# A change to a kernel

A Trainium2 kernel in Tile. Each change is traced through the code before it is run; then its result is given, and at the end why.

## The inputs

From the reference program:

~~~python
D_MODEL = 1024
BATCH = 1
SEQ = 512
DEPTH = 2
GRID_W = 64
CTX_LEN = 256
N_MIXERS = 2
EXPAND = 2
E_WIDTH = EXPAND * D_MODEL
HEAD_K = 128
N_HEADS = E_WIDTH // HEAD_K
HEAD_V = E_WIDTH // N_HEADS
CHUNK = 16
CONV_W = 31
EPS = 1e-6
kernel_name = "hgrn2_conformer_hybrid_dit"
_first_inputs = setup_inputs
_narrow_inputs = setup_inputs
_drawn_inputs = setup_inputs
def setup_inputs(seed: int = 0) -> dict:
    key = jax.random.key(seed)
    ks = jax.random.split(key, 20)
    n_a = (DEPTH + 1) // 2
    n_b = DEPTH // 2
    f32 = jnp.float32
    def w(k, shape, fan_in):
        return jax.random.normal(k, shape, f32) * fan_in ** -0.5
    def small(k, shape, s=0.02):
        return jax.random.normal(k, shape, f32) * s
    return {
        "x": jax.random.normal(ks[0], (BATCH, SEQ, D_MODEL), f32),
        "c": jax.random.normal(ks[1], (BATCH, D_MODEL), f32),
        "ctx": jax.random.normal(ks[2], (BATCH, CTX_LEN, D_MODEL), f32),
        "c_ctx": jax.random.normal(ks[3], (D_MODEL,), f32),
        "norm_g": 1.0 + small(ks[4], (DEPTH, D_MODEL)),
        "ada_w": w(ks[5], (DEPTH, D_MODEL, 3 * D_MODEL), D_MODEL),
        "ada_b": small(ks[6], (DEPTH, 3 * D_MODEL)),
        "hgrn_w_in": w(ks[7], (n_a, D_MODEL, 5 * E_WIDTH), D_MODEL),
        "hgrn_lb_logits": small(ks[8], (2, n_a, E_WIDTH), 0.1),
        "hgrn_norm_g": 1.0 + small(ks[9], (n_a, HEAD_V)),
        "hgrn_w_out": w(ks[10], (n_a, E_WIDTH, D_MODEL), E_WIDTH),
        "conv_w_in": w(ks[11], (n_b, D_MODEL, 3 * E_WIDTH), D_MODEL),
        "conv_b_in": small(ks[12], (n_b, 3 * E_WIDTH)),
        "conv_dw": w(ks[13], (n_b, CONV_W, E_WIDTH), CONV_W),
        "conv_dw_b": small(ks[14], (n_b, E_WIDTH)),
        "conv_ln_g": 1.0 + small(ks[15], (n_b, E_WIDTH)),
        "conv_ln_b": small(ks[16], (n_b, E_WIDTH)),
        "conv_w_out": w(ks[17], (n_b, E_WIDTH, D_MODEL), E_WIDTH),
        "conv_b_out": small(ks[18], (n_b, D_MODEL)),
        "final_norm_g": 1.0 + small(ks[19], (D_MODEL,)),
    }
def setup_inputs(seed=0):
    import zlib
    import numpy as np
    out = dict(_first_inputs(seed))
    spreads = {}
    factors = {}
    for name, (base, spread) in spreads.items():
        noise = np.random.default_rng([zlib.crc32(name.encode()), seed]).standard_normal(out[name].shape)
        drawn = base * np.exp(spread * noise) if base else spread * noise
        out[name] = __import__('jax').numpy.asarray(drawn.astype(out[name].dtype))
    for name, factor in factors.items():
        out[name] = (out[name] * factor).astype(out[name].dtype)
    return out
def setup_inputs(seed=0):
    out = dict(_narrow_inputs(seed))
    wider = {'ctx': 8.81,
     'c_ctx': 9.73,
     'norm_g': 5.02,
     'hgrn_norm_g': 6.29,
     'conv_b_in': 10.69,
     'conv_dw_b': 8.26,
     'conv_ln_g': 9.41,
     'conv_ln_b': 11.87,
     'conv_b_out': 6.23,
     'final_norm_g': 3.16}
    for name, times in wider.items():
        mean = out[name].mean()
        out[name] = (mean + times * (out[name] - mean)).astype(out[name].dtype)
    return out
def setup_inputs(seed=0):
    import zlib
    import numpy as np
    out = dict(_drawn_inputs(seed))
    spreads = {}
    factors = {}
    for name, (base, spread) in spreads.items():
        noise = np.random.default_rng([zlib.crc32(name.encode()), seed]).standard_normal(out[name].shape)
        drawn = base * np.exp(spread * noise) if base else spread * noise
        out[name] = __import__('jax').numpy.asarray(drawn.astype(out[name].dtype))
    for name, factor in factors.items():
        out[name] = (out[name] * factor).astype(out[name].dtype)
    return out
~~~

## The kernel

This version passes the check below. Parts that the changes do not touch are left out, as marked.

~~~python
from contextlib import ExitStack
import numpy as np
import concourse.bass as bass
import concourse.tile as tile
from concourse import mybir
from concourse._compat import with_exitstack
F32 = mybir.dt.float32
F32R = mybir.dt.float32r
U8 = mybir.dt.uint8
AF = mybir.ActivationFunctionType
ALU = mybir.AluOpType
PSUM = bass.MemoryType.PSUM
P = 128
D = 1024
KD = D // P
L = 512
LC = 256
LT = L + LC
E2 = 2048
NH = 16
NB = L // P
CH = 16
NCH = L // CH
EPS = 1e-6
GRID = 64
ROWS = L // GRID
TAPS = 31
NDFT = 79
NR = 1 + 3 * ((NDFT - 1) // 2)
EMAX = 2.0 ** 60
ZMIN = -41.0
ADA_F32 = 3
C_RESET = 0
C_PRE = C_RESET + L
C_SUF = C_PRE + 256
C_IDN = C_SUF + 256
C_MASK = C_IDN + P
C_FWD = C_MASK + 5 * P
C_INV = C_FWD + P
C_TAP = C_INV + GRID
C_END = C_TAP + P
def cut(ap, offset, dims):
    return bass.AP(tensor=ap.tensor, offset=ap.offset + offset, ap=[ap.ap[0]] + [list(d) for d in dims])
@with_exitstack
def hybrid_kernel(ctx: ExitStack, tc: tile.TileContext, xT, ctxT, cvec, consts, norm_g, ada_b, ada_a, ada_c,
                  lb_logits, w_in, w_v, hnorm_g, w_out, c_in, c_bab, c_gate, c_dw, c_cols, c_out, c_outb, out):
    nc = tc.nc
    mm = nc.tensor.matmul
    act = nc.scalar.activation
    V = nc.vector
    G = nc.gpsimd
    nc.scalar.add_instruction(mybir.InstLoadActFuncSet(name=f"I-{nc.next_id()}", act_func_set_id=6, ins=[], outs=[], engine=mybir.EngineType.Activation))
    cpool = ctx.enter_context(tc.tile_pool(name="cpool", bufs=1))
    wpool = ctx.enter_context(tc.tile_pool(name="wpool", bufs=3))
    l0 = ExitStack()
    ps_p = l0.enter_context(tc.tile_pool(name="ps_p", bufs=3, space=PSUM))
    ps_s = l0.enter_context(tc.tile_pool(name="ps_s", bufs=2, space=PSUM))
    ps_o = l0.enter_context(tc.tile_pool(name="ps_o", bufs=1, space=PSUM))
    ps_m = l0.enter_context(tc.tile_pool(name="ps_m", bufs=2, space=PSUM))
    p0 = l0.enter_context(tc.tile_pool(name="p0", bufs=1))
    x_sb = cpool.tile([P, KD, L], F32, name="x_sb")
    h_hi = cpool.tile([P, KD, L], F32R, name="h_hi")
    h_lo = cpool.tile([P, KD, L], F32R, name="h_lo")
    cv = cpool.tile([P, KD, 2], F32, name="cv")
# ... lines 65 to 67 left out
    kc = p0.tile([P, C_MASK], F32, name="kc")
# ... lines 69 to 73 left out
    ng = cpool.tile([P, 2, KD], F32, name="ng")
    nc.gpsimd.dma_start(out=ng, in_=norm_g)
    ab = cpool.tile([P, 2, 24], F32, name="ab")
    nc.gpsimd.dma_start(out=ab, in_=ada_b)
    hng = cpool.tile([P, 1], F32, name="hng")
    lbl = cpool.tile([P, 2, NH], F32, name="lbl")
    ccols = cpool.tile([P, 5, NH], F32, name="ccols")
    outb = cpool.tile([P, 2, KD], F32, name="outb")
    ones = cpool.tile([P, P], F32, name="ones")
    V.memset(ones, 1.0)
    eps = cpool.tile([P, 1], F32, name="eps")
    V.memset(eps, EPS)
    zeros = cpool.tile([1, P], F32R, name="zeros")
    V.memset(zeros.bitcast(F32), 0.0)
    V.tensor_copy(out=zeros, in_=zeros.bitcast(F32))
    def sigmoid_of_exp(t, pool_min=True):
        (G if pool_min else V).tensor_scalar(out=t, in0=t, scalar1=EMAX, scalar2=None, op0=ALU.min)
        act(out=t, in_=t, func=AF.Ln, bias=1.0)
        act(out=t, in_=t, func=AF.Exp, scale=-1.0)
    sc = cpool.tile([P, KD, 2], F32, name="sc")
    act(out=sc, in_=cv, func=AF.Exp, scale=-1.0)
    sigmoid_of_exp(sc, False)
    V.tensor_tensor(out=sc, in0=sc, in1=cv, op=ALU.mult)
    sc4 = cpool.tile([P, KD, 4], F32R, name="sc4")
    V.tensor_copy(out=sc4[:, :, 0:2], in_=sc)
    V.tensor_tensor(out=sc4[:, :, 2:4], in0=sc, in1=sc4[:, :, 0:2].bitcast(F32), op=ALU.subtract)
    mod_s = cpool.tile([P, KD, 2], F32, name="mod_s")
    mod_g = cpool.tile([P, KD, 2], F32, name="mod_g")
    ab1 = cpool.tile([P, KD], F32, name="ab1")
    V.tensor_scalar(out=ab1, in0=ab[:, 0, KD:2 * KD], scalar1=1.0, scalar2=None, op0=ALU.add)
    def split(pool, raw, shape, name, lo_eng, tags, bufs):
        hi = pool.tile([P] + shape, F32R, name=f"{name}_hi", tag=tags[0], bufs=bufs)
        act(out=hi, in_=raw, func=AF.Copy)
        lo = pool.tile([P] + shape, F32R, name=f"{name}_lo", tag=tags[1], bufs=bufs)
        lo_eng.tensor_tensor(out=lo, in0=raw, in1=hi.bitcast(F32), op=ALU.subtract)
        return hi, lo
    def ada_start(jj, pool, sel):
        ps = ps_m.tile([P, 512], F32, name=f"adaps{jj}", tag="ms")
        for kk in range(4):
            raw = pool.tile([P, 2, 512], F32, name=f"ada{jj}_{kk}", tag="araw", bufs=6)
            nc.sync.dma_start(out=raw, in_=ada_a[jj, kk])
            if jj < ADA_F32:
                for k in range(2):
                    mm(ps[0:2], lhsT=sc[:, 2 * kk + k, :], rhs=raw[:, k, :], start=(kk == 0 and k == 0), stop=(kk == 3 and k == 1))
                continue
            hi, lo = split(pool, raw, [2, 512], f"ada{jj}_{kk}", V if kk % 2 else G, ("ahi", "alo"), 3)
            for k in range(2):
                mm(ps[0:4], lhsT=sc4[:, 2 * kk + k, :], rhs=hi[:, k, :], start=(kk == 0 and k == 0), stop=False)
            for k in range(2):
                mm(ps[0:2], lhsT=sc4[:, 2 * kk + k, 0:2], rhs=lo[:, k, :], start=False, stop=(kk == 3 and k == 1))
        n = 2 if jj < ADA_F32 else 4
        row = pool.tile([4, 512], F32, name=f"adarow{jj}", tag="adarow", bufs=2)
        V.tensor_copy(out=row[0:n], in_=ps[0:n])
        pt_ = ps_m.tile([P, 512], F32, name=f"adat{jj}", tag="ms")
# ... lines 128 to 134 left out
    adac = cpool.tile([P, 32], F32, name="adac")
    def ada_piece(src, col, psp=ps_m):
        raw = wpool.tile([P, KD, P], F32, name=f"adb{col}", tag="raw")
        nc.sync.dma_start(out=raw, in_=src)
        acc = wpool.tile([P, P], F32, name=f"adacc{col}", tag="adacc", bufs=2)
        V.tensor_scalar(out=acc, in0=raw[:, 0, :], scalar1=sc[:, 0, 0:1], scalar2=None, op0=ALU.mult)
        for k in range(1, KD):
            V.scalar_tensor_tensor(out=acc, in0=raw[:, k, :], scalar=sc[:, k, 0:1], in1=acc, op0=ALU.mult, op1=ALU.add)
        ps = psp.tile([P, 512], F32, name=f"adbps{col}", tag="ms")
        mm(ps[:, 0:1], lhsT=acc, rhs=ones[:, 0:1], start=True, stop=True)
        lay, c0 = (0, 16 + col) if col < 8 else (1, col - 8)
        V.tensor_tensor(out=adac[:, col:col + 1], in0=ps[:, 0:1], in1=ab[:, lay, c0:c0 + 1], op=ALU.add)
    def rms_rstd(src, T, pool, psp, name):
        acc = pool.tile([P, T], F32, name=f"{name}_acc", tag=f"acc{T}", bufs=1)
        for k in range(KD):
# ... lines 150 to 152 left out
            sq = pool.tile([P, T], F32, name=f"{name}_sq{k}", tag=f"sq{T}", bufs=2)
            act(out=sq, in_=src[k], func=AF.Square)
            V.tensor_tensor(out=acc, in0=acc, in1=sq, op=ALU.add)
        ps = psp.tile([P, 512], F32, name=f"{name}_ss", tag="ms")
        mm(ps[:, :T], lhsT=ones, rhs=acc, start=True, stop=True)
        act(out=acc, in_=ps[:, :T], func=AF.Ln, scale=1.0 / D, bias=eps)
        act(out=acc, in_=acc, func=AF.Exp, scale=-0.5)
        return acc
    def modulate(t, k, gcol, scol, hi, lo):
        act(out=hi[:, k, :], in_=t, func=AF.Identity, scale=gcol, bias=scol)
        V.tensor_scalar(out=t, in0=t, scalar1=gcol, scalar2=scol, op0=ALU.mult, op1=ALU.add)
        V.tensor_tensor(out=lo[:, k, :], in0=t, in1=hi[:, k, :].bitcast(F32), op=ALU.subtract)
    def wpiece(src, shape, name, lo_eng):
        raw = wpool.tile([P] + shape, F32, name=f"{name}_raw", tag="raw")
        nc.sync.dma_start(out=raw, in_=src)
        return split(wpool, raw, shape, name, lo_eng, ("whi", "wlo"), 3)
    with l0:
        hc_hi = p0.tile([P, KD, LC], F32R, name="hc_hi")
        hc_lo = p0.tile([P, KD, LC], F32R, name="hc_lo")
        masks = p0.tile([P, 5, P], U8, name="masks")
        a1s = [p0.tile([P, L], F32, name=f"a1_{i}") for i in range(2)]
        a2s = [p0.tile([P, L], F32, name=f"a2_{i}") for i in range(1)]
        for t in a1s + a2s:
            V.memset(t, 0.0)
        with tc.tile_pool(name="pinit", bufs=1) as pi:
            mk = pi.tile([P, 5, P], F32, name="mk")
            nc.gpsimd.dma_start(out=mk, in_=consts[:, C_MASK:C_FWD].rearrange("p (a b) -> p a b", a=5))
            V.tensor_copy(out=masks, in_=mk)
            sel = pi.tile([4, 2], F32, name="sel")
            V.tensor_tensor(out=sel, in0=ident[0:4, 0:2], in1=ident[0:4, 2:4], op=ALU.add)
            rs = rms_rstd([x_sb[:, k, :] for k in range(KD)], L, pi, ps_m, "rx")
            wfirst, early, done = {}, [], {}
            for jj in range(4):
                ada_start(jj, pi, sel)
                if jj == 0:
                    c_sb = pi.tile([P, KD, LC], F32, name="c_sb")
                    for i in range(2):
                        nc.sync.dma_start(out=c_sb[:, 4 * i:4 * i + 4, :], in_=ctxT[:, 4 * i:4 * i + 4, :])
                    rc = rms_rstd([c_sb[:, k, :] for k in range(KD)], LC, pi, ps_m, "rc")
                else:
                    raw = pi.tile([P, KD, P], F32, name=f"wz0_{jj}_raw", tag="araw", bufs=6)
                    nc.sync.dma_start(out=raw, in_=w_in[2 + (jj - 1) % 2, 0, (jj - 1) // 2])
                    wfirst[jj - 1] = split(wpool, raw, [KD, P], f"wz0_{jj}", V, ("whi", "wlo"), 3)
                    early.append(ps_p.tile([P, 512], F32, name=f"pzs{jj}", tag="pj"))
                for k in (2 * jj, 2 * jj + 1):
                    t = pi.tile([P, L], F32, name=f"xn{k}", tag="nn", bufs=KD)
                    V.tensor_tensor(out=t, in0=x_sb[:, k, :], in1=rs, op=ALU.mult)
                    modulate(t, k, mod_g[:, k, 0:1], mod_s[:, k, 0:1], h_hi, h_lo)
                    G.tensor_tensor(out=c_sb[:, k, :], in0=c_sb[:, k, :], in1=rc, op=ALU.mult)
                    modulate(c_sb[:, k, :], k, mod_g[:, k, 1:2], mod_s[:, k, 1:2], hc_hi, hc_lo)
                for i, ps in enumerate(early):
                    hi, lo = wfirst[i]
                    for k in range(done.get(i, 0), 2 * jj + 2):
                        mm(ps, lhsT=hi[:, k, :], rhs=h_hi[:, k, :], start=(k == 0), stop=False)
                        mm(ps, lhsT=hi[:, k, :], rhs=h_lo[:, k, :], start=False, stop=False)
                        mm(ps, lhsT=lo[:, k, :], rhs=h_hi[:, k, :], start=False, stop=(k == KD - 1))
                    done[i] = 2 * jj + 2
            nc.sync.dma_start(out=hng, in_=hnorm_g)
# ... lines 211 to 213 left out
            lb = cpool.tile([P, 2, NH], F32, name="lb")
            lbe = cpool.tile([P, 2, NH], F32, name="lbe")
            V.tensor_tensor(out=lbe, in0=lbl, in1=lbl, op=ALU.subtract)
            act(out=lbe, in_=lbe, func=AF.Exp)
            V.reciprocal(out=lb, in_=lbe)
            V.tensor_tensor(out=lbe, in0=lbe, in1=lb, op=ALU.mult)
            V.tensor_tensor(out=lb, in0=lbe, in1=lbe, op=ALU.subtract)
            lb1 = cpool.tile([P, 2, NH], F32, name="lb1")
            V.tensor_scalar(out=lb1, in0=lb, scalar1=-1.0, scalar2=1.0, op0=ALU.mult, op1=ALU.add)
            lnl = cpool.tile([P, 2, NH], F32, name="lnl")
            V.tensor_scalar(out=lnl, in0=lb1, scalar1=1.0 / EMAX, scalar2=None, op0=ALU.max)
            act(out=lnl, in_=lnl, func=AF.Ln)
        pt = l0.enter_context(tc.tile_pool(name="pt", bufs=1))
        def proj(w, rhi, rlo, T, name):
            hi, lo = w
            ps = ps_p.tile([P, 512], F32, name=name, tag="pj")
            for k in range(KD):
                mm(ps[:, :T], lhsT=hi[:, k, :], rhs=rhi[:, k, :], start=(k == 0), stop=False)
                mm(ps[:, :T], lhsT=hi[:, k, :], rhs=rlo[:, k, :], start=False, stop=False)
            for k in range(KD):
                mm(ps[:, :T], lhsT=lo[:, k, :], rhs=rhi[:, k, :], start=False, stop=(k == KD - 1))
            return ps
        def proj_v(ws, lhi, llo, t, name):
            ps = ps_p.tile([P, 512], F32, name=name, tag="pj")
            c = slice(t * P, (t + 1) * P)
            for k in range(KD):
                hi, lo = ws[k // 4]
                mm(ps[:, :256], lhsT=lhi[:, k, c], rhs=hi[:, k % 4, :], start=(k == 0), stop=False)
                mm(ps[:, :256], lhsT=llo[:, k, c], rhs=hi[:, k % 4, :], start=False, stop=False)
            for k in range(KD):
                hi, lo = ws[k // 4]
                mm(ps[:, :256], lhsT=lhi[:, k, c], rhs=lo[:, k % 4, :], start=False, stop=(k == KD - 1))
            return ps
        def silu_of(ps, t, name):
            e = pt.tile([P, L], F32, name=f"{name}_e", tag="se", bufs=2)
            V.tensor_scalar(out=t, in0=ps, scalar1=ZMIN, scalar2=None, op0=ALU.max)
            act(out=e, in_=t, func=AF.Exp, scale=-1.0)
            act(out=e, in_=e, func=AF.Ln, bias=1.0)
            act(out=e, in_=e, func=AF.Exp, scale=-1.0)
            V.tensor_tensor(out=t, in0=t, in1=e, op=ALU.mult)
        og = {}
        def gla(h, j, sg, qs, v, gs):
            n = f"h{h}"
            sigmoid_of_exp(sg)
            gt = pt.tile([P, 2, LT], F32, name=f"{n}_gt", tag="gt", bufs=1)
            for d in range(2):
                act(out=gt[:, d, :], in_=sg[:, d, :], func=AF.Ln, scale=lb1[:, d, h:h + 1], bias=lb[:, d, h:h + 1])
            V.tensor_tensor_scan(out=gt[:, 0, 0:L], data0=reset, data1=gt[:, 0, 0:L], initial=0.0, op0=ALU.mult, op1=ALU.add)
            V.tensor_tensor_scan(out=gt[:, 1, 0:L][:, ::-1], data0=reset, data1=gt[:, 1, 0:L][:, ::-1], initial=0.0,
                                 op0=ALU.mult, op1=ALU.add)
            ec = pt.tile([P, 2, LC], F32, name=f"{n}_ec", tag="ec", bufs=1)
            G.memset(ec[:, 0, LC - 1:LC], 0.0)
            G.memset(ec[:, 1, 0:1], 0.0)
            cm1 = ones[:, 0:1]
            V.tensor_tensor_scan(out=ec[:, 0, 0:LC - 1][:, ::-1], data0=cm1.broadcast_to([P, LC - 1]),
                                 data1=gt[:, 0, L + 1:LT][:, ::-1], initial=0.0, op0=ALU.mult, op1=ALU.add)
            V.tensor_tensor_scan(out=ec[:, 1, 1:LC], data0=cm1.broadcast_to([P, LC - 1]), data1=gt[:, 1, L:LT - 1], initial=0.0,
                                 op0=ALU.mult, op1=ALU.add)
            for d in range(2):
                act(out=ec[:, d], in_=ec[:, d], func=AF.Exp, bias=lnl[:, d, h:h + 1])
            V.scalar_tensor_tensor(out=ec, in0=sg[:, :, L:LT], scalar=1.0, in1=ec, op0=ALU.subtract, op1=ALU.mult, reverse0=True)
            pst_ = ps_m.tile([P, 4, P], F32, name=f"{n}_ct", tag="ms")
            for d in range(2):
                for t in range(2):
                    mm(pst_[:, 2 * d + t, :], lhsT=ec[:, d, t * P:(t + 1) * P], rhs=ident, start=True, stop=True)
            act(out=ec, in_=cut(pst_, 0, [[LC, 2], [1, LC]]), func=AF.Copy)
            S = pt.tile([P, 2, NB, P], F32, name=f"{n}_S", tag="S", bufs=1)
            cj = slice(j * P, (j + 1) * P)
            for d in range(2):
                p_ = ps_m.tile([P, 512], F32, name=f"{n}_s0{d}", tag="ms")
                for t in range(2):
                    mm(p_[:, :P], lhsT=ec[:, d, t * P:(t + 1) * P], rhs=v[:, NB + t, cj], start=(t == 0), stop=(t == 1))
                act(out=S[:, d, 0 if d == 0 else NB - 1, :], in_=p_[:, :P], func=AF.Copy)
            g0 = gt[:, 0, :]
            tot = pt.tile([P, 258], F32, name=f"{n}_tot", tag="tot", bufs=1)
            G.memset(tot[:, 0:258:257], 0.0)
            ref = pt.tile([P, 2, 2, NCH], F32, name=f"{n}_ref", tag="ref", bufs=1)
            for d in range(2):
                te = cut(g0, d * LT + (CH - 1 if d == 0 else 0), [[0, 4], [CH, NCH]])
                V.tensor_copy(out=cut(tot, 1 + d * 128, [[NCH, 4], [1, NCH]]), in_=te)
            rr = cut(g0, CH // 2, [[LT - 1, 2], [CH, NCH]])
            te2 = cut(tot, 1, [[128, 2], [1, NCH]])
            G.tensor_tensor(out=ref[:, 1], in0=te2, in1=rr, op=ALU.subtract)
            pre = pt.tile([P, 2, 4, NCH], F32, name=f"{n}_pre", tag="pre", bufs=1)
            suf = pt.tile([P, 2, 4, NCH], F32, name=f"{n}_suf", tag="suf", bufs=1)
# ... lines 299 to 303 left out
            fac = pt.tile([P, 2, 2, 4, NCH], F32, name=f"{n}_fac", tag="fac", bufs=1)
            for d in range(2):
                a, b = (pre, suf) if d == 0 else (suf, pre)
                rd = cut(g0, d * (LT - 1) + CH // 2, [[0, 4], [CH, NCH]])
                gd = cut(ref, 64 + d * NCH, [[0, 4], [1, NCH]])
                G.tensor_tensor(out=fac[:, 0, d], in0=a[:, d], in1=rd, op=ALU.add)
                G.tensor_tensor(out=fac[:, 1, d], in0=b[:, d], in1=gd, op=ALU.add)
            act(out=fac, in_=fac, func=AF.Exp)
            dec = pt.tile([P, 2, NB], F32, name=f"{n}_dec", tag="dec", bufs=1)
            for d in range(2):
                o = d * 128 + (7 if d == 0 else 0)
                G.tensor_tensor(out=dec[:, d], in0=cut(fac, o + 3 * NCH, [[8, NB]]), in1=cut(fac, 256 + o, [[8, NB]]), op=ALU.mult)
            f16 = pt.tile([P, NCH], F32, name=f"{n}_f16", tag="f16", bufs=1)
            G.tensor_tensor(out=cut(f16, 0, [[2, 16]]), in0=cut(fac, 256, [[2, 16]]), in1=cut(fac, 1, [[2, 16]]), op=ALU.mult)
            G.tensor_tensor(out=cut(f16, 1, [[2, 16]]), in0=cut(fac, 256 + 128 + 1, [[2, 16]]), in1=cut(fac, 128, [[2, 16]]), op=ALU.mult)
            V.tensor_copy(out=ref[:, 0], in_=rr)
            gx = cut(g0, 0, [[LT, 2], [CH, NCH], [1, CH]])
            V.tensor_tensor(out=gx, in0=gx, in1=cut(ref, 0, [[NCH, 2], [1, NCH], [0, CH]]), op=ALU.subtract)
            df = gt[:, :, 0:L]
            qh = pt.tile([P, 2, L], F32, name=f"{n}_qh", tag="qh", bufs=1)
            kh = pt.tile([P, 2, L], F32, name=f"{n}_kh", tag="kh", bufs=1)
            act(out=qh, in_=df, func=AF.Exp)
            for d in range(2):
                act(out=kh[:, d], in_=df[:, d], func=AF.Exp, scale=-1.0, bias=lnl[:, d, h:h + 1])
            V.tensor_tensor(out=qh, in0=qh, in1=cut(qs, 0, [[0, 2], [1, L]]), op=ALU.mult)
            V.scalar_tensor_tensor(out=kh, in0=sg[:, :, 0:L], scalar=1.0, in1=kh, op0=ALU.subtract, op1=ALU.mult, reverse0=True)
            kb = pt.tile([P, 2, 3 * P], F32, name=f"{n}_kb", tag="kb", bufs=1)
            V.tensor_tensor(out=cut(kb, 0, [[3 * P, 2], [CH, 24], [1, CH]]), in0=cut(kh, 0, [[L + P, 2], [CH, 24], [1, CH]]),
                            in1=cut(fac, 256 + 3 * NCH, [[128 + 8, 2], [1, 24], [0, CH]]), op=ALU.mult)
            for d in range(2):
                p_ = ps_m.tile([P, 512], F32, name=f"{n}_kt{d}", tag="ms")
# ... lines 335 to 337 left out
                p2 = ps_m.tile([P, 512], F32, name=f"{n}_pp{d}", tag="ms")
# ... lines 339 to 341 left out
                for i in range(3):
                    if d == 0:
                        src, dst, pb, db = i, i + 1, i, i
                    else:
                        src, dst, pb, db = 3 - i, 2 - i, 2 - i, 3 - i
                    V.scalar_tensor_tensor(out=S[:, d, dst, :], in0=S[:, d, src, :], scalar=dec[:, d, db:db + 1],
                                           in1=kb[:, d, pb * P:(pb + 1) * P], op0=ALU.mult, op1=ALU.add)
            a1, a2 = a1s[h % 2], a2s[0]
            for lev in (2, 1, 0):
# ... lines 351 to 353 left out
                kl = pt.tile([P, L], F32, name=f"{n}_kl{lev}", tag="lk", bufs=2)
# ... lines 355 to 358 left out
                else:
                    ql = pt.tile([P, L], F32, name=f"{n}_ql{lev}", tag="lq", bufs=2)
# ... lines 361 to 368 left out
                p_ = ps_s.tile([P, 512], F32, name=f"{n}_sc{lev}", tag="sc")
                for b in range(NB):
                    bs = slice(b * P, (b + 1) * P)
                    if lev == 0:
                        qq = cut(qh, L + b * P, [[2 * CH, 4], [CH - L, 2], [1, CH]])
                    else:
                        qq = ql[:, bs]
                    mm(p_[:, bs], lhsT=kl[:, bs], rhs=qq, start=True, stop=True)
                V.copy_predicated(out=cut(a1, 0, [[P, NB], [1, P]]), mask=cut(masks, lev * P, [[0, NB], [1, P]]), data=cut(p_, 0, [[P, NB], [1, P]]))
            for d in range(2):
                p_ = ps_s.tile([P, 512], F32, name=f"{n}_dg{d}", tag="sc")
                for b in range(NB):
                    bs = slice(b * P, (b + 1) * P)
                    mm(p_[:, bs], lhsT=kh[:, d, bs], rhs=qh[:, d, bs], start=True, stop=True)
                if d == 0:
                    V.copy_predicated(out=cut(a1, 0, [[P, NB], [1, P]]), mask=cut(masks, 3 * P, [[0, NB], [1, P]]), data=cut(p_, 0, [[P, NB], [1, P]]))
                else:
                    V.copy_predicated(out=cut(a2, 0, [[P, NB], [1, P]]), mask=cut(masks, 4 * P, [[0, NB], [1, P]]), data=cut(p_, 0, [[P, NB], [1, P]]))
            A = pt.tile([P, L], F32, name=f"{n}_A", tag="lq", bufs=2)
            G.tensor_tensor(out=A, in0=a1, in1=a2, op=ALU.add)
            qv = cut(qh, 0, [[L, 2], [CH, NCH], [1, CH]])
            V.tensor_tensor(out=qv, in0=qv,
                            in1=cut(fac, 3 * NCH, [[128, 2], [1, NCH], [0, CH]]), op=ALU.mult)
            po = ps_o.tile([P, 512], F32, name=f"{n}_o", tag="o")
            mm(po, lhsT=zeros, rhs=h_hi[0:1, 0, :], start=True, stop=False)
            for b in range(NB):
                bs = slice(b * P, (b + 1) * P)
                mm(po[:, bs], lhsT=v[:, b, cj], rhs=A[:, bs], start=False, stop=False)
                for d in range(2):
                    mm(po[:, bs], lhsT=S[:, d, b, :], rhs=qh[:, d, bs], start=False, stop=(b == NB - 1 and d == 1))
            sq = pt.tile([P, L], F32, name=f"{n}_sq", tag="osq", bufs=1)
            act(out=sq, in_=po, func=AF.Square)
            pr = ps_m.tile([P, 512], F32, name=f"{n}_ms", tag="ms")
            mm(pr, lhsT=ones, rhs=sq, start=True, stop=True)
            act(out=sq, in_=pr, func=AF.Ln, scale=1.0 / P, bias=eps)
            act(out=sq, in_=sq, func=AF.Exp, scale=-0.5)
            V.tensor_tensor(out=sq, in0=sq, in1=po, op=ALU.mult)
            V.scalar_tensor_tensor(out=sq, in0=sq, scalar=hng, in1=gs, op0=ALU.mult, op1=ALU.mult)
            hi = pt.tile([P, L], F32R, name=f"{n}_oh", tag="oh", bufs=4)
            lo = pt.tile([P, L], F32R, name=f"{n}_ol", tag="ol", bufs=4)
            act(out=hi, in_=sq, func=AF.Copy)
            V.tensor_tensor(out=lo, in0=sq, in1=hi.bitcast(F32), op=ALU.subtract)
            og[h] = (hi, lo)
        def out_proj(hs):
            n = len(hs)
            for mq in range(4):
                hi, lo = wpiece(w_out[mq, :, hs[0]:hs[0] + n, :], [n, 256], f"wo{hs[0]}_{mq}", V)
                for mi in range(2):
                    m = mq * 2 + mi
                    c = slice(mi * P, (mi + 1) * P)
                    ps = ps_p.tile([P, 512], F32, name=f"op{hs[0]}_{m}", tag="pj")
                    for i, h in enumerate(hs):
                        mm(ps, lhsT=hi[:, i, c], rhs=og[h][0], start=(i == 0), stop=False)
                        mm(ps, lhsT=hi[:, i, c], rhs=og[h][1], start=False, stop=False)
                        mm(ps, lhsT=lo[:, i, c], rhs=og[h][0], start=False, stop=(i == n - 1))
                    V.scalar_tensor_tensor(out=x_sb[:, m, :], in0=ps, scalar=adac[:, m:m + 1], in1=x_sb[:, m, :], op0=ALU.mult,
                                           op1=ALU.add)
        for gi in range(8):
            sgs = [pt.tile([P, 2, LT], F32, name=f"sg{gi}_{j}", tag="sg", bufs=2) for j in range(2)]
            for j in range(2):
                for d in range(2):
                    if gi == 0 and 2 * j + d < 3:
                        w, ps = wfirst[2 * j + d], early[2 * j + d]
                    else:
                        w = wpiece(w_in[2 + d, gi, j], [KD, P], f"wz{gi}_{d}{j}", V)
                        ps = proj(w, h_hi, h_lo, L, f"pz{gi}_{d}{j}")
                    act(out=sgs[j][:, d, 0:L], in_=ps, func=AF.Exp, scale=-1.0)
                    ps = proj(w, hc_hi, hc_lo, LC, f"pc{gi}_{d}{j}")
                    act(out=sgs[j][:, d, L:LT], in_=ps[:, :LC], func=AF.Exp, scale=-1.0)
            qss = []
            for j in range(2):
                w = wpiece(w_in[0, gi, j], [KD, P], f"wq{gi}_{j}", V)
                ps = proj(w, h_hi, h_lo, L, f"pq{gi}_{j}")
                qs = pt.tile([P, L], F32, name=f"qs{gi}_{j}", tag="qs", bufs=2)
                silu_of(ps, qs, f"q{gi}_{j}")
                qss.append(qs)
            ws = [wpiece(w_v[gi, kh], [4, 256], f"wv{gi}_{kh}", V) for kh in range(2)]
            v = pt.tile([P, 6, 256], F32, name=f"v{gi}", tag="v", bufs=2)
            for t in range(6):
                if t < NB:
                    ps = proj_v(ws, h_hi, h_lo, t, f"pv{gi}_{t}")
                else:
                    ps = proj_v(ws, hc_hi, hc_lo, t - NB, f"pv{gi}_{t}")
                act(out=v[:, t, :], in_=ps[:, :256], func=AF.Copy)
            gss = []
            for j in range(2):
                w = wpiece(w_in[4, gi, j], [KD, P], f"wg{gi}_{j}", V)
                ps = proj(w, h_hi, h_lo, L, f"pg{gi}_{j}")
                gs = pt.tile([P, L], F32, name=f"gs{gi}_{j}", tag="gs", bufs=2)
                silu_of(ps, gs, f"g{gi}_{j}")
                gss.append(gs)
            if gi % 2 == 0 and gi:
                out_proj(list(range(2 * gi - 4, 2 * gi)))
            for j in range(2):
                gla(2 * gi + j, j, sgs[j], qss[j], v, gss[j])
            for col in range(*((0, 4, 8, 11, 14, 17, 20, 22, 24)[gi:gi + 2])):
                ada_piece(ada_c[col], col)
        out_proj([12, 13])
        out_proj([14, 15])
    with ExitStack() as l1:
        pa = l1.enter_context(tc.tile_pool(name="pa", bufs=4, space=PSUM))
        pf = l1.enter_context(tc.tile_pool(name="pf", bufs=2, space=PSUM))
        pm = l1.enter_context(tc.tile_pool(name="pm", bufs=2, space=PSUM))
        p1 = l1.enter_context(tc.tile_pool(name="p1", bufs=1))
        m1 = p1.tile([P, KD], F32, name="m1")
        V.tensor_scalar(out=m1, in0=adac[:, 16:24], scalar1=1.0, scalar2=None, op0=ALU.add)
        V.tensor_tensor(out=m1, in0=m1, in1=ng[:, 1, :], op=ALU.mult)
        with tc.tile_pool(name="pmod", bufs=1) as pd:
            xg = []
            for k in range(KD):
                t = pd.tile([P, L], F32, name=f"xg{k}", tag="nn", bufs=KD)
                act(out=t, in_=x_sb[:, k, :], func=AF.Copy, scale=m1[:, k:k + 1])
                xg.append(t)
            rs = rms_rstd([x_sb[:, k, :] for k in range(KD)], L, pd, pm, "r1")
            for k in range(KD):
                V.tensor_tensor(out=xg[k], in0=xg[k], in1=rs, op=ALU.mult)
                act(out=h_hi[:, k, :], in_=xg[k], func=AF.Identity, bias=adac[:, 8 + k:9 + k])
                V.scalar_tensor_tensor(out=h_lo[:, k, :], in0=xg[k], scalar=adac[:, 8 + k:9 + k], in1=h_hi[:, k, :].bitcast(F32),
                                       op0=ALU.add, op1=ALU.subtract)
        fraw = p1.tile([P, P], F32, name="fraw")
        nc.gpsimd.dma_start(out=fraw, in_=consts[:, C_FWD:C_INV])
        f_hi = p1.tile([P, P], F32R, name="f_hi")
        f_lo = p1.tile([P, P], F32R, name="f_lo")
        V.tensor_copy(out=f_hi, in_=fraw)
        V.tensor_tensor(out=f_lo, in0=fraw, in1=f_hi.bitcast(F32), op=ALU.subtract)
        inv = p1.tile([P, GRID], F32, name="inv")
        nc.gpsimd.dma_start(out=inv, in_=consts[:, C_INV:C_TAP])
        tap = p1.tile([P, P], F32, name="tap")
        nc.gpsimd.dma_start(out=tap, in_=consts[:, C_TAP:C_END])
        y = []
        s1 = p1.tile([P, L], F32, name="s1")
        with tc.tile_pool(name="pu", bufs=1) as pu:
            for g in range(4):
                bb = pu.tile([P, 2, 512], F32, name=f"bb{g}", tag="bb", bufs=1)
                nc.gpsimd.dma_start(out=bb, in_=c_bab[:, :, g * 512:(g + 1) * 512].partition_broadcast(P))
                dw = pu.tile([TAPS, 512], F32, name=f"dw{g}", tag="dw", bufs=1)
                nc.gpsimd.dma_start(out=dw, in_=c_dw[:, g * 512:(g + 1) * 512])
                wt = pu.tile([P, 512], F32, name=f"wt{g}", tag="wt", bufs=1)
                ps = pm.tile([P, 512], F32, name=f"wtp{g}", tag="ms")
                mm(ps[:NR], lhsT=tap[:TAPS, :NR], rhs=dw, start=True, stop=True)
                act(out=wt[:NR], in_=ps[:NR], func=AF.Copy)
                sgl = [pu.tile([P, 512], F32, name=f"sgl{g}_{t}", tag="sgl", bufs=4) for t in range(NB)]
                uh = [pu.tile([P, 512], F32R, name=f"uh{g}_{t}", tag="uh", bufs=4) for t in range(NB)]
                ul = [pu.tile([P, 512], F32R, name=f"ul{g}_{t}", tag="ul", bufs=4) for t in range(NB)]
                for part in (1, 0):
                    pss = [pa.tile([P, 512], F32, name=f"pa{part}_{g}_{t}", tag="pa") for t in range(NB)]
                    for kq in range(4):
                        hi, lo = wpiece(c_in[part, g, kq], [2, 512], f"ci{part}_{g}_{kq}", V if kq % 2 else G)
                        for t in range(NB):
                            c = slice(t * P, (t + 1) * P)
                            for k in range(2):
                                mm(pss[t], lhsT=h_hi[:, 2 * kq + k, c], rhs=hi[:, k, :], start=(kq == 0 and k == 0), stop=False)
                                mm(pss[t], lhsT=h_lo[:, 2 * kq + k, c], rhs=hi[:, k, :], start=False, stop=False)
                            for k in range(2):
                                mm(pss[t], lhsT=h_hi[:, 2 * kq + k, c], rhs=lo[:, k, :], start=False, stop=(kq == 3 and k == 1))
                    for t in range(NB):
                        if part == 1:
                            V.tensor_tensor(out=sgl[t], in0=pss[t], in1=bb[:, 1, :], op=ALU.add)
                            act(out=sgl[t], in_=sgl[t], func=AF.Sigmoid)
                        else:
                            ta = pu.tile([P, 512], F32, name=f"ta{g}_{t}", tag="ta", bufs=2)
# ... lines 530 to 533 left out
                pr = [pu.tile([P, 512], F32, name=f"pr{g}_{r}", tag="pr", bufs=8) for r in range(ROWS)]
                for r in range(ROWS):
                    ps = pf.tile([P, 512], F32, name=f"pf{g}_{r}", tag="pf")
# ... lines 537 to 541 left out
                for i in range(4):
                    ct = 4 * g + i
                    ps = pm.tile([P, 512], F32, name=f"pi{ct}", tag="ms")
                    for r in range(ROWS):
                        mm(ps[:, r * GRID:(r + 1) * GRID], lhsT=pr[r][:NR, i * P:(i + 1) * P], rhs=inv[:NR, :], start=True, stop=True)
                    y.append(p1.tile([P, L], F32, name=f"y{ct}", tag="y", bufs=NH))
                    act(out=y[ct], in_=ps, func=AF.Identity, bias=ccols[:, 0, ct:ct + 1])
                    if ct == 0:
                        V.tensor_copy(out=s1, in_=y[0])
                    else:
                        V.tensor_tensor(out=s1, in0=s1, in1=y[ct], op=ALU.add)
                ada_piece(ada_c[24 + 2 * g], 24 + 2 * g, pm)
                ada_piece(ada_c[25 + 2 * g], 25 + 2 * g, pm)
        pg = l1.enter_context(tc.tile_pool(name="pg", bufs=1))
        gb = pg.tile([P, KD], F32, name="gb")
        V.tensor_tensor(out=gb, in0=adac[:, 24:32], in1=outb[:, 0, :], op=ALU.mult)
        for m in range(KD):
            act(out=x_sb[:, m, :], in_=x_sb[:, m, :], func=AF.Identity, bias=gb[:, m:m + 1])
        ps = pm.tile([P, 512], F32, name="mean", tag="ms")
        mm(ps, lhsT=ones, rhs=s1, start=True, stop=True)
        mean = pg.tile([P, L], F32, name="mean_sb")
        act(out=mean, in_=ps, func=AF.Copy, scale=1.0 / E2)
        s2 = [pg.tile([P, L], F32, name=f"s2_{i}") for i in range(2)]
        for ct in range(NH):
# ... lines 566 to 569 left out
            else:
                sq = pg.tile([P, L], F32, name=f"sq{ct}", tag="lsq", bufs=4)
                act(out=sq, in_=y[ct], func=AF.Square)
                eng.tensor_tensor(out=acc, in0=acc, in1=sq, op=ALU.add)
        ps = pm.tile([P, 512], F32, name="var", tag="ms")
        mm(ps, lhsT=ones, rhs=s2[0], start=True, stop=False)
        mm(ps, lhsT=ones, rhs=s2[1], start=False, stop=True)
        rstd = pg.tile([P, L], F32, name="rstd")
        act(out=rstd, in_=ps, func=AF.Ln, scale=1.0 / E2, bias=eps)
        act(out=rstd, in_=rstd, func=AF.Exp, scale=-0.5)
        for ct in range(NH):
            V.tensor_tensor(out=y[ct], in0=y[ct], in1=rstd, op=ALU.mult)
            V.tensor_scalar(out=y[ct], in0=y[ct], scalar1=ccols[:, 2, ct:ct + 1], scalar2=ccols[:, 3, ct:ct + 1],
                            op0=ALU.mult, op1=ALU.add)
            s = pg.tile([P, L], F32, name=f"ys{ct}", tag="lsq", bufs=4)
# ... lines 585 to 587 left out
        for ct in range(NH):
            w = wpiece(c_gate[ct], [KD, P], f"cg{ct}", G)
            ps = pa.tile([P, 512], F32, name=f"pgt{ct}", tag="pa")
            for k in range(KD):
                mm(ps, lhsT=w[0][:, k, :], rhs=h_hi[:, k, :], start=(k == 0), stop=False)
                mm(ps, lhsT=w[0][:, k, :], rhs=h_lo[:, k, :], start=False, stop=False)
            for k in range(KD):
                mm(ps, lhsT=w[1][:, k, :], rhs=h_hi[:, k, :], start=False, stop=(k == KD - 1))
            gate = pg.tile([P, L], F32, name=f"gate{ct}", tag="gate", bufs=NH)
            act(out=gate, in_=ps, func=AF.Sigmoid, bias=ccols[:, 1, ct:ct + 1])
            V.scalar_tensor_tensor(out=gate, in0=ps, scalar=ccols[:, 1, ct:ct + 1], in1=gate, op0=ALU.add, op1=ALU.mult)
            V.tensor_tensor(out=gate, in0=gate, in1=y[ct], op=ALU.mult)
            zhi.append(p1.tile([P, L], F32R, name=f"zhi{ct}", tag="y", bufs=NH))
            act(out=zhi[ct], in_=gate, func=AF.Copy)
            zlo.append(pg.tile([P, L], F32R, name=f"zlo{ct}", tag="zlo", bufs=NH))
            V.tensor_tensor(out=zlo[ct], in0=gate, in1=zhi[ct].bitcast(F32), op=ALU.subtract)
        fs = pg.tile([P, L], F32, name="fs")
        for mq in range(4):
            ps2 = [pa.tile([P, 512], F32, name=f"cop{mq}_{mi}", tag="pa") for mi in range(2)]
            for kq in range(4):
                hi, lo = wpiece(c_out[mq, :, 4 * kq:4 * kq + 4, :], [4, 256], f"co{mq}_{kq}", V if kq % 2 else G)
                for mi in range(2):
                    c = slice(mi * P, (mi + 1) * P)
# ... lines 611 to 617 left out
            for mi in range(2):
# ... lines 619 to 623 left out
                else:
                    sq = pg.tile([P, L], F32, name=f"fsq{m}", tag="lsq", bufs=4)
                    act(out=sq, in_=x_sb[:, m, :], func=AF.Square)
                    if m < KD - 1:
                        V.tensor_tensor(out=fs, in0=fs, in1=sq, op=ALU.add)
                act(out=x_sb[:, m, :], in_=x_sb[:, m, :], func=AF.Copy, scale=outb[:, 1, m:m + 1])
        pss = pf.tile([P, 512], F32, name="fss", tag="pf")
        mm(pss, lhsT=ones, rhs=fs, start=True, stop=False)
        mm(pss, lhsT=ones, rhs=sq, start=False, stop=True)
        act(out=rstd, in_=pss, func=AF.Ln, scale=1.0 / D, bias=eps)
        act(out=rstd, in_=rstd, func=AF.Exp, scale=-0.5)
        for m in range(KD):
            (G if m % 3 == 2 else V).tensor_tensor(out=x_sb[:, m, :], in0=x_sb[:, m, :], in1=rstd, op=ALU.mult)
            nc.sync.dma_start(out=out[:, m, :], in_=x_sb[:, m, :])
def _constants():
# ... lines 639 to 658 left out
    B = np.concatenate([np.ones((1, GRID)), ur + ui, ur, ui])
    A = np.concatenate([np.ones((1, TAPS)), wr, wi - wr, wr + wi])
    cr, ci = 2 * np.cos(au) / n, -2 * np.sin(au) / n
    C = np.concatenate([np.ones((1, GRID)) / n, cr + ci, ci, -cr])
# ... lines 663 to 665 left out
    k[:TAPS, C_TAP:C_TAP + NR] = A.T
    return k
def _layout(x, c, ctx, c_ctx, norm_g, ada_w, ada_b, hgrn_w_in, hgrn_lb_logits, hgrn_norm_g, hgrn_w_out, conv_w_in, conv_b_in,
            conv_dw, conv_dw_b, conv_ln_g, conv_ln_b, conv_w_out, conv_b_out, final_norm_g):
    def cols(a, n):
        return a.reshape(a.shape[:-1] + (n, P))
    d = {}
    d["xT"] = x[0].T.reshape(KD, P, L).transpose(1, 0, 2)
    d["ctxT"] = ctx[0].T.reshape(KD, P, LC).transpose(1, 0, 2)
    d["cvec"] = np.stack([c[0], c_ctx]).reshape(2, KD, P).transpose(2, 1, 0)
    d["consts"] = _constants()
# ... lines 677 to 681 left out
    d["lb_logits"] = hgrn_lb_logits[:, 0].reshape(2, NH, P).transpose(2, 0, 1)
    d["w_in"] = hgrn_w_in[0].reshape(KD, P, 5, 8, 2, P).transpose(2, 3, 4, 1, 0, 5)
    d["w_v"] = hgrn_w_in[0][:, E2:2 * E2].reshape(2, 4, P, 8, 256).transpose(3, 0, 2, 1, 4)
    d["hnorm_g"] = hgrn_norm_g[0].reshape(P, 1)
# ... lines 686 to 693 left out
    d["c_outb"] = np.stack([conv_b_out[0], final_norm_g]).reshape(2, KD, P).transpose(2, 0, 1)
    return {k: np.ascontiguousarray(v) for k, v in d.items()}
def kernel(**inputs):
    import concourse.bacc as _bacc
    from concourse.bass_utils import run_bass_kernel_spmd as _run
    arrays = {f"in_{k}": v for k, v in _layout(**{k: np.asarray(v) for k, v in inputs.items()}).items()}
    nc = _bacc.Bacc("TRN2", target_bir_lowering=False, num_devices=1)
    args = [nc.dram_tensor(k, v.shape, mybir.dt.from_np(v.dtype), kind="ExternalInput").ap() for k, v in arrays.items()]
    args.append(nc.dram_tensor("out_0", (P, KD, L), F32, kind="ExternalOutput").ap())
    with tile.TileContext(nc, schedule_with_timeline_sim=True) as tc:
        hybrid_kernel(tc, *args)
    r = _run(nc, [arrays], core_ids=[0])
    got = np.asarray(r.results[0]["out_0"])
    return np.ascontiguousarray(got.transpose(1, 0, 2).reshape(D, L).T)[None]
~~~

## The check

Each version is built for the chip and then run in the instruction-level simulator with its race detector on. The run must end, and the outputs must be finite and agree with the reference within bounds. A version can fail by a data race, a semaphore race, a deadlock, NaN or inf, wrong values, a read of memory that it has not written, or a refusal by the build. The simulator fills memory that was never written with NaN and refuses most reads of bytes that still belong to an earlier tile. Tile gives a tile its slot at its first write; tiles of one tag take their slots in the order in which the code first writes them, while other ready work may be reordered; a deadlock over slots is found when the kernel is built. The race detector takes semaphore waits and drains, with what follows from them, as order. Queue order serves between TensorE's matmuls and transposes, except in the row-tile case below; on another engine it does not order a compute instruction's write after an earlier compute instruction's read, whatever the distance. It also counts as data races, when nothing orders them, two engines on one PSUM bank and 32-partition quadrant, reads included; two matmuls from different row tiles of one tiling mode into one bank and quadrant; and two Pool instructions in which different Q7 cores both read or both write the same 16 partitions, the cores being counted from each operand's start partition. A wait on an engine's compute instruction covers its earlier compute instructions. Most reads of SBUF or PSUM bytes last written under another tensor's name are refused, padding included.

## Change 1, to the kernel above

~~~diff
--- before.py
+++ after.py
@@ -252,7 +252,7 @@
             act(out=e, in_=e, func=AF.Exp, scale=-1.0)
             V.tensor_tensor(out=t, in0=t, in1=e, op=ALU.mult)
         og = {}
-        def gla(h, j, sg, qs, v, gs):
+        def gla(h, j, sg, qs, v):
             n = f"h{h}"
             sigmoid_of_exp(sg)
             gt = pt.tile([P, 2, LT], F32, name=f"{n}_gt", tag="gt", bufs=1)
@@ -396,6 +396,9 @@
                 mm(po[:, bs], lhsT=v[:, b, cj], rhs=A[:, bs], start=False, stop=False)
                 for d in range(2):
                     mm(po[:, bs], lhsT=S[:, d, b, :], rhs=qh[:, d, bs], start=False, stop=(b == NB - 1 and d == 1))
+            return po
+        def readout(h, po, gs):
+            n = f"h{h}"
             sq = pt.tile([P, L], F32, name=f"{n}_sq", tag="osq", bufs=1)
             act(out=sq, in_=po, func=AF.Square)
             pr = ps_m.tile([P, 512], F32, name=f"{n}_ms", tag="ms")
@@ -423,25 +426,25 @@
                         mm(ps, lhsT=lo[:, i, c], rhs=og[h][0], start=False, stop=(i == n - 1))
                     V.scalar_tensor_tensor(out=x_sb[:, m, :], in0=ps, scalar=adac[:, m:m + 1], in1=x_sb[:, m, :], op0=ALU.mult,
                                            op1=ALU.add)
-        for gi in range(8):
-            sgs = [pt.tile([P, 2, LT], F32, name=f"sg{gi}_{j}", tag="sg", bufs=2) for j in range(2)]
-            for j in range(2):
-                for d in range(2):
-                    if gi == 0 and 2 * j + d < 3:
-                        w, ps = wfirst[2 * j + d], early[2 * j + d]
-                    else:
-                        w = wpiece(w_in[2 + d, gi, j], [KD, P], f"wz{gi}_{d}{j}", V)
-                        ps = proj(w, h_hi, h_lo, L, f"pz{gi}_{d}{j}")
-                    act(out=sgs[j][:, d, 0:L], in_=ps, func=AF.Exp, scale=-1.0)
-                    ps = proj(w, hc_hi, hc_lo, LC, f"pc{gi}_{d}{j}")
-                    act(out=sgs[j][:, d, L:LT], in_=ps[:, :LC], func=AF.Exp, scale=-1.0)
-            qss = []
-            for j in range(2):
-                w = wpiece(w_in[0, gi, j], [KD, P], f"wq{gi}_{j}", V)
-                ps = proj(w, h_hi, h_lo, L, f"pq{gi}_{j}")
-                qs = pt.tile([P, L], F32, name=f"qs{gi}_{j}", tag="qs", bufs=2)
-                silu_of(ps, qs, f"q{gi}_{j}")
-                qss.append(qs)
+        def proj_z(gi, j):
+            sg = pt.tile([P, 2, LT], F32, name=f"sg{gi}_{j}", tag="sg", bufs=2)
+            for d in range(2):
+                if gi == 0 and 2 * j + d < 3:
+                    w, ps = wfirst[2 * j + d], early[2 * j + d]
+                else:
+                    w = wpiece(w_in[2 + d, gi, j], [KD, P], f"wz{gi}_{d}{j}", V)
+                    ps = proj(w, h_hi, h_lo, L, f"pz{gi}_{d}{j}")
+                act(out=sg[:, d, 0:L], in_=ps, func=AF.Exp, scale=-1.0)
+                ps = proj(w, hc_hi, hc_lo, LC, f"pc{gi}_{d}{j}")
+                act(out=sg[:, d, L:LT], in_=ps[:, :LC], func=AF.Exp, scale=-1.0)
+            return sg
+        def proj_silu(part, gi, j, tag):
+            w = wpiece(w_in[part, gi, j], [KD, P], f"w{tag}{gi}_{j}", V)
+            ps = proj(w, h_hi, h_lo, L, f"p{tag}{gi}_{j}")
+            t = pt.tile([P, L], F32, name=f"{tag}s{gi}_{j}", tag=f"{tag}s", bufs=2)
+            silu_of(ps, t, f"{tag}{gi}_{j}")
+            return t
+        def proj_values(gi):
             ws = [wpiece(w_v[gi, kh], [4, 256], f"wv{gi}_{kh}", V) for kh in range(2)]
             v = pt.tile([P, 6, 256], F32, name=f"v{gi}", tag="v", bufs=2)
             for t in range(6):
@@ -450,21 +453,33 @@
                 else:
                     ps = proj_v(ws, hc_hi, hc_lo, t - NB, f"pv{gi}_{t}")
                 act(out=v[:, t, :], in_=ps[:, :256], func=AF.Copy)
-            gss = []
-            for j in range(2):
-                w = wpiece(w_in[4, gi, j], [KD, P], f"wg{gi}_{j}", V)
-                ps = proj(w, h_hi, h_lo, L, f"pg{gi}_{j}")
-                gs = pt.tile([P, L], F32, name=f"gs{gi}_{j}", tag="gs", bufs=2)
-                silu_of(ps, gs, f"g{gi}_{j}")
-                gss.append(gs)
-            if gi % 2 == 0 and gi:
-                out_proj(list(range(2 * gi - 4, 2 * gi)))
-            for j in range(2):
-                gla(2 * gi + j, j, sgs[j], qss[j], v, gss[j])
-            for col in range(*((0, 4, 8, 11, 14, 17, 20, 22, 24)[gi:gi + 2])):
+            return v
+        for gi in range(8):
+            h = 2 * gi
+            if gi < 7:
+                sgs = [proj_z(gi, j) for j in range(2)]
+                qss = [proj_silu(0, gi, j, "q") for j in range(2)]
+                v = proj_values(gi)
+                gss = [proj_silu(4, gi, j, "g") for j in range(2)]
+                if gi == 1:
+                    out_proj([0, 1])
+                elif gi % 2:
+                    out_proj(list(range(2 * gi - 4, 2 * gi)))
+                for j in range(2):
+                    po = gla(h + j, j, sgs[j], qss[j], v)
+                    readout(h + j, po, gss[j])
+            else:
+                sg, qs = proj_z(gi, 0), proj_silu(0, gi, 0, "q")
+                v = proj_values(gi)
+                po = gla(h, 0, sg, qs, v)
+                sg, qs = proj_z(gi, 1), proj_silu(0, gi, 1, "q")
+                readout(h, po, proj_silu(4, gi, 0, "g"))
+                po = gla(h + 1, 1, sg, qs, v)
+                out_proj([10, 11, 12, 13])
+                readout(h + 1, po, proj_silu(4, gi, 1, "g"))
+                out_proj([14, 15])
+            for col in range(*((0, 4, 8, 12, 15, 18, 21, 24, 24)[gi:gi + 2])):
                 ada_piece(ada_c[col], col)
-        out_proj([12, 13])
-        out_proj([14, 15])
     with ExitStack() as l1:
         pa = l1.enter_context(tc.tile_pool(name="pa", bufs=4, space=PSUM))
         pf = l1.enter_context(tc.tile_pool(name="pf", bufs=2, space=PSUM))
~~~

### Trace

1. The hunks, in the diff's order.
 - `gla` loses its `gs` parameter.
 - `gla` now ends at `return po`. The tail becomes `readout(h, po, gs)`, which holds `sq` (tag `osq`, 1 slot), `pr` (tag `ms`) and `hi`/`lo` (tags `oh`/`ol`, 4 slots each).
 - The inline projections become `proj_z`, `proj_silu` and `proj_values`, with tags `sg`, `qs`, `gs` and `v`, 2 slots each.
 - The group loop is rewritten. `out_proj` moves to gi = 1, 3, 5 and 7, and gi = 7 interleaves its two heads.
 - The `ada_piece` boundaries change from `(0, 4, 8, 11, 14, 17, 20, 22, 24)` to `(0, 4, 8, 12, 15, 18, 21, 24, 24)`.
 - The two trailing `out_proj` calls go.

2. Helper bodies. `proj_z(gi, j)` keeps `wfirst[2 * j + d]` for 2j+d = 0, 1, 2 at gi = 0, and the fourth weight is loaded. `sg` is [P, 2, 768]; columns 0:512 and 512:768 are written for both d. `proj_silu(0, gi, j, "q")` gives tag `qs`, and `proj_silu(4, gi, j, "g")` gives tag `gs`, with the same weight indices 0 and 4 as before. The operands and engines match the removed lines, so no shape or legality question arises.

3. The `gla`/`readout` cut. Does the tail use a name local to `gla`? It uses `n`, `po`, `gs`, `hng`, `eps`, `ones`, `pt`, `ps_m` and `og`. `n` is redefined and `po` and `gs` are passed in; the rest belong to the enclosing function. `cj` and `S` are used only before the return. The cut closes by scope.

4. `po`, tag `o`, one bank. For h = 14, `po` stays live across `proj_z(7, 1)` and `proj_silu(4, 7, 0, "g")`. Those take `pj` banks and no `o` bank. The `po` of head 15 is first written in the second `gla`, and the last reader of the head 14 one is `V.tensor_tensor(out=sq, in0=sq, in1=po, op=ALU.mult)` in `readout(14)`, which is earlier in the code. There is no slot cycle here.

5. Tags in gi = 7. `sg7_0` and `sg7_1` follow `sg6_*`, whose last reads are in the gi = 6 `gla` calls. The same holds for `qs`. `gs7_0` and `gs7_1` follow `gs6_*`, which were read by earlier `readout` calls. `v7` serves both `gla` calls in one of its two slots. These close.

6. `oh`/`ol`, 4 slots each. Counting the live heads at the end of each group:
 - gi = 0 writes 0 and 1.
 - gi = 1 runs `out_proj([0, 1])`, then writes 2 and 3.
 - gi = 2 writes 4 and 5, so 2, 3, 4 and 5 are live.
 - gi = 3 runs `out_proj([2, 3, 4, 5])`, then writes 6 and 7.
 - gi = 4 writes 8 and 9; gi = 5 consumes 6 to 9, then writes 10 and 11.
 - gi = 6 writes 12 and 13, so 10 to 13 fill all four slots.
 - gi = 7 reaches `readout(h, po, proj_silu(4, gi, 0, "g"))` for head 14 before `out_proj([10, 11, 12, 13])` in the code.

 The fifth tile must therefore wait for the slot of head 10, whose last readers come later in the code.

7. Is that a cycle? `hi` of 14 waits for the matmuls of `out_proj([10, 11, 12, 13])`. Those need `raw`, `whi` and `wlo` pieces, `pj` banks and `og[10..13]`. The preceding users of the piece tags and of `pj` are the gi = 7 projections, ending with the `g` projection of head 14, and none of them reads `og[14]`. `sq` of head 14 holds the `osq` slot meanwhile, but the next `osq` write is in `readout(15)`, after that `out_proj`. The `po` of head 14 is released before `hi` is needed. No edge runs from `hi` of 14 back to its own wait, and other ready work may be moved ahead of it. The dependency lines show no cycle, though this is the tightest slot arrangement in the change.

8. Coverage of heads: [0, 1], [2..5], [6..9], [10..13], [14, 15]. All sixteen are projected once. In `out_proj([0, 1])` the slice `w_out[mq, :, 0:2, :]` has shape [2, 256], the shape that the removed `out_proj([12, 13])` used. The accumulation group runs i = 0 to n - 1, with start at i = 0 and stop at i = 1. This closes.

9. `adac` and its writers. The only writer in the layer 0 code is `ada_piece`: `V.tensor_tensor(out=adac[:, col:col + 1], in0=ps[:, 0:1], ...)`, one column per call. With the new boundaries, gi = 0 runs columns 0 to 3, gi = 1 runs 4 to 7, gi = 2 runs 8 to 11, gi = 3 runs 12 to 14, gi = 4 runs 15 to 17, gi = 5 runs 18 to 20, gi = 6 runs 21 to 23, and gi = 7 runs none. In total 0 to 23 are written, so the set is complete. The loop stands at the end of each trip.

10. `adac` and its readers. `out_proj` reads `scalar=adac[:, m:m + 1]` with `m = mq * 2 + mi`, for mq 0 to 3 and mi 0 and 1, so columns 0 to 7 on every call. Which columns exist at the first call? It now stands at gi = 1, `if gi == 1: out_proj([0, 1])`, before that trip's `gla` calls and before its `ada_piece` loop. Only columns 0 to 3 have been written. At mq = 2, mi = 0, m is 4, and the instruction reads `adac[:, 4:5]`, whose producer comes later in the code. m = 5, 6 and 7 do the same.

11. Can scheduling close it? A read traced before a write makes the later write wait for the read, so ordering by dependency fixes the wrong order. In the old loop the first `out_proj` was at gi = 2, after columns 0 to 7 were complete. `adac` comes from `cpool` with one slot under its own name, has no memset, and gets its slot at the column 0 write. No printed line fills columns 4 to 7 before this read; the left-out lines of `ada_start` precede the definition of `adac`.

12. Consequence. The four reads take bytes that this kernel has not written, which the simulator holds as NaN. The product goes into `x_sb[:, m, :]` for m = 4 to 7 and would reach every output through the RMS sum over k. The unwritten read is the cause and the NaN its consequence.

13. The space of `pt` is not enlarged: the tags and slot counts are those of the removed lines. The later layer reads `adac[:, 8:24]`, all written by the end of gi = 6.

14. Weighing. The slot wait of step 7 shows no cycle and remains only a possible build failure. The read of `adac[:, 4:8]` at gi = 1 is fixed by code order and holds on every schedule. The forecast is a failure by a read of never-written memory, with NaN as its visible follow-on.

Verdict before the run: it reads memory that it has not written, or goes out of bounds (chance of passing: 3 in 100).

### Result

The version read memory that it had not written, or went out of bounds.

~~~text
RuntimeError: Attempt to read data for sbuf tensor adac_116 (id: 25) accessed memory that's uninitialized
~~~

## Trying a fix

Step 10 already found this: the uninitialized tensor `adac_116` is `adac`, read by `out_proj([0, 1])` at gi = 1 with columns 4 to 7 unwritten. The boundaries must supply columns 0 to 7 by the end of gi = 0; this keeps the moved projection.

~~~diff
--- before.py
+++ after.py
@@ -479,5 +479,5 @@
                 readout(h + 1, po, proj_silu(4, gi, 1, "g"))
                 out_proj([14, 15])
-            for col in range(*((0, 4, 8, 12, 15, 18, 21, 24, 24)[gi:gi + 2])):
+            for col in range(*((0, 8, 10, 12, 15, 18, 21, 24, 24)[gi:gi + 2])):
                 ada_piece(ada_c[col], col)
     with ExitStack() as l1:
~~~

The trips now write columns 0 to 7, 8 and 9, 10 and 11, then 12 to 23 as before, so every column read by `out_proj` precedes it. Tags and space stay equal. The failing version had already passed its build, which speaks against the `oh` slot deadlock of step 7, but the moved pieces alter the schedule, and later faults may have been hidden by the early stop. A pass is likely. Chance of passing: 90 in 100.

The patched version passed the check.

The run confirms that the patched version passes the check; it was not run on a chip. The patch cures the fault: columns 0 to 7 of `adac` are written before `out_proj([0, 1])`. It gives up the even spread of four pieces over each of gi = 0, 1 and 2, which now run 8, 2 and 2. "The boundaries must supply columns 0 to 7 by the end of gi = 0" is too strong: the `ada_piece` loop could stand before `out_proj` in each trip.

## Why change 1 failed

The deciding rule comes from the check: memory may not be read before it is written. Tile orders by traced dependencies, so a write later in the code waits for the early read and cannot supply it.

Before the change the same first boundaries were safe, because `out_proj` first ran at gi = 2.

By the code, a chip would be harmed too: in half of the blocks of `x_sb` the update from heads 0 and 1 would be scaled by stale bytes. Not run.

The trace in hindsight. Steps 10 and 11 decide the case and hold. The recount of step 9 holds too: 4 + 4 + 4 + 3 + 3 + 3 + 3 + 0 = 24 columns.

The message confirms the tensor, not the column. The doubt of steps 6 and 7, head 14's `oh`/`ol` tiles waiting for `out_proj([10, 11, 12, 13])`, is settled for the build and simulator: the patched version keeps that order and passes. The NaN of step 12 is a follow-on that was not seen, since the simulator stopped at the read. Step 11's remark that the left-out lines of `ada_start` precede the definition of `adac` is true but shows nothing, because `ada_start` is called after that definition. That the left-out lines do not fill all of columns 4 to 7 is borne out by the message: had they done so before `out_proj([0, 1])`, the read would not have been refused.

To carry over. When a call is moved to an earlier loop trip, list every column of each shared tensor that it reads and check which of them have been written by then; a full count at the end of the loop does not cover an earlier read.
